# A change to a kernel

A Trainium2 kernel in Tile. Each change is traced through the code before it is run; then its result is given, and at the end why.

## The inputs

From the reference program:

~~~python
D_MODEL = 1024
BATCH = 1
SEQ = 256
DEPTH = 2
HEAD_DIM = 64
N_HEADS_A = 8
N_HEADS_B = 8
N_HEADS_C = 8
N_HEADS_D = 8
MOBA_BLOCK = 256
MOBA_TOPK = 3
MOBA_Q_CHUNK = 32
DILATED_BRANCHES = ((128, 1), (512, 4), (2048, 16))
Q_BLOCK = 128
MLA_Q_RANK = 256
MLA_KV_RANK = 256
MLA_NOPE_DIM = 64
MLA_ROPE_DIM = 32
MLA_V_DIM = 64
ROPE_THETA = 10000.0
REL_BUCKETS = 32
REL_MAX_DIST = 2048
D_FF = 2816
CONV_WIDTH = 3
NORM_EPS = 1e-6
N_EVEN = (DEPTH + 1) // 2
N_ODD = DEPTH // 2
AB_IN = 3 * HEAD_DIM * (N_HEADS_A + N_HEADS_B)
AB_OUT = HEAD_DIM * (N_HEADS_A + N_HEADS_B)
CD_IN = MLA_Q_RANK + MLA_KV_RANK + MLA_ROPE_DIM + 3 * HEAD_DIM * N_HEADS_D
CD_OUT = MLA_V_DIM * N_HEADS_C + HEAD_DIM * N_HEADS_D
N_META = 16
EPS = 1e-6
A_HEADS = 4
A_HEAD_DIM = 64
A_WIDTH = A_HEADS * A_HEAD_DIM
A_DECAY_RANK = 64
A_ICLR_RANK = 64
A_GATE_RANK = 128
A_GN_EPS = 64e-5
A_DECAY_SCALE = 0.6065306597126334
A_TOTAL = 3 * A_WIDTH + 2 * A_DECAY_RANK + 2 * A_ICLR_RANK + A_GATE_RANK
def setup_inputs(seed=0):
    out = dict(first_inputs(seed))
    for name, value in second_inputs(seed + 1).items():
        if name != "x":
            out[name + "_2"] = value
    return out
def setup_inputs(seed=0):
    import zlib
    import numpy as np
    out = dict(_drawn_inputs(seed))
    spreads = {}
    factors = {'mla_q_norm_g': 8.0,
     'ffn_conv_b': 2.738,
     'rw_gn_g_2': 5.429,
     'rw_gn_b_2': 5.88,
     'gl_norm_g_2': 5.336,
     'norm2_g_2': 3.317,
     'final_g_2': 2.76}
    for name, (base, spread) in spreads.items():
        noise = np.random.default_rng([zlib.crc32(name.encode()), seed]).standard_normal(out[name].shape)
        drawn = base * np.exp(spread * noise) if base else spread * noise
        out[name] = jnp.asarray(drawn.astype(out[name].dtype))
    for name, factor in factors.items():
        out[name] = (out[name] * factor).astype(out[name].dtype)
    return out
~~~

## The kernel

This version passes the check below. Parts that the changes do not touch are left out, as marked.

~~~python
import numpy as np
L, S, D, KD = 272, 256, 1024, 8
FF, FFE, NE, CAP = 2816, 1408, 16, 34
def _c(a):
    return np.ascontiguousarray(a)
def _cols(v):
    return np.asarray(v).reshape(-1, 128).T
def _slab(w):
    k, n = w.shape
    return w.reshape(k // 128, 128, n).transpose(1, 0, 2)
def _chunks(w, groups):
    return np.concatenate([_slab(w[:, g]).reshape(128, -1) for g in groups], axis=1)
# ... lines 13 to 38 left out
    return _c(np.concatenate(arrs, axis=1))
def constants():
# ... lines 41 to 64 left out
    oh = np.zeros((32, 384), f32)
    ok = (d >= 0) & (d < S)
    oh[_t5_bucket(np.maximum(d, 0)), np.arange(384)] = ok
    base_a = np.where(ok, 0.0, -1e30)
    mult = (d <= 128).astype(int) + ((d % 4 == 0) & (d <= 512)) + ((d % 16 == 0) & (d <= 2048))
# ... lines 70 to 89 left out
    for dd in range(2):
        f = (lambda a, b: a < b) if dd == 0 else (lambda a, b: a > b)
        g = (lambda a, b: a <= b) if dd == 0 else (lambda a, b: a >= b)
        parts = [g(pq, q64), f(pq, q64)]
# ... lines 94 to 103 left out
    for n in range(5):
        items.append((f"lv{n}", np.where(rev, lv[n, 1], lv[n, 0])))
    items.append(("id32", r32 == q[None]))
    t = np.arange(320)
    items.append(("gs", np.tile(np.concatenate([t % 64 != 0, t % 64 != 63]), (128, 1))))
    out["cst_2"] = _pack(C2, items)
    return out
# ... lines 111 to 117 stand in the diff
    A["xT"] = _c(_slab(_c(x.T)).reshape(128, -1))
    A["metaT"] = _c(_slab(_c(I["meta_2"].T)).reshape(128, -1))
    A["cT"] = _c(_cols(I["c"][0]))
    A["relT"] = _c(I["rel_bias"].T)
    v = []
    for l in range(2):
        v += [_cols(I["ada_b"][l]), _cols(I["mix_pre_g"][l]), _cols(I["mix_post_g"][l]), _cols(I["ffn_pre_g"][l]),
              _cols(I["ffn_post_g"][l])]
        v += [_cols(I["ffn_conv_w"][l][j]) for j in range(3)] + [_cols(I["ffn_conv_b"][l])]
    v += [_cols(I["mla_q_norm_g"][0]), _cols(I["mla_kv_norm_g"][0])]
    A["vec1"] = _c(np.concatenate(v, 1))
    v = []
    for l in range(2):
        g64 = np.asarray(I["gl_norm_g_2"][l])
        v += [_cols(I["norm1_g_2"][l]), _cols(I["rw_shift_2"][l][0]), _cols(I["rw_shift_2"][l][1])]
        v += [_cols(I["rw_w0_2"][l][d]) for d in range(2)] + [_cols(I["rw_a0_2"][l][d]) for d in range(2)]
        v += [_cols(I[n][l]) for n in ("rw_k_k_2", "rw_k_a_2", "rw_r_k_2", "rw_gn_g_2", "rw_gn_b_2", "df_subln_g_2")]
        v += [_cols(I["gl_gate_b_2"][l][d]) for d in range(2)] + [np.concatenate([g64, g64])[:, None]]
        v += [_cols(I["norm2_g_2"][l])]
    v += [_cols(I["final_g_2"])]
    A["vec2"] = _c(np.concatenate(v, 1))
    A["dlam"] = _c(np.broadcast_to(np.asarray(I["df_lam_2"]).reshape(1, 512), (128, 512)))
    sw = []
    for l in range(2):
        gate = np.zeros((128, 256), np.float32)
        for d in range(2):
# ... lines 144 to 150 stand in the diff
    w = lambda n: np.asarray(I[n])[0]
    A["ab_in"] = _c(w("ab_w_in").reshape(8, 128, 6, 512).transpose(2, 1, 0, 3).reshape(6, 128, 4096))
    A["ab_out"] = _c(w("ab_w_out").reshape(8, 128, 2, 512).transpose(2, 1, 0, 3).reshape(2, 128, 4096))
    A["cd_out"] = _c(w("cd_w_out").reshape(8, 128, 2, 512).transpose(2, 1, 0, 3).reshape(2, 128, 4096))
    ci = w("cd_w_in")
    main = np.concatenate([ci[:, :512], ci[:, 544:]], 1)
    A["cd_in"] = _c(main.reshape(8, 128, 4, 512).transpose(2, 1, 0, 3).reshape(4, 128, 4096))
    A["cd_kr"] = _c(_slab(np.concatenate([ci[:, 512:544], ci[:, 528:544], ci[:, 512:528]], 1)).reshape(128, 512))
    uq = w("mla_w_uq").reshape(256, 8, 96)
    uq = np.concatenate([uq, uq[:, :, 80:96], uq[:, :, 64:80]], 2).reshape(256, 1024)
    A["uqkv"] = _c(np.concatenate([_slab(uq).reshape(128, -1), _slab(w("mla_w_ukv")).reshape(128, -1)], 1))
    up = np.asarray(I["ffn_w_up"])
# ... lines 163 to 170 left out
    A["w_in2"] = _c(np.stack([_chunks(np.asarray(I["w_in_2"][l]), W2_GROUPS) for l in range(2)]))
    A["w_out2"] = _c(np.asarray(I["w_out_2"]).reshape(2, 8, 128, 2, 512)[:, MIX_ORDER].transpose(0, 3, 2, 1, 4)
                     .reshape(2, 2, 128, 4096))
    eg = [_r(0, 512), _r(512, 1024), _r(1024, 1408)]
    for n in ("1", "3"):
        e = np.asarray(I[f"e_w{n}_2"]).reshape(2, NE, 8, 128, FFE).transpose(0, 1, 3, 2, 4)
        o = np.empty((2, NE, 128, 8 * FFE), np.float32)
        off = 0
        for g in eg:
            m = 8 * len(g)
            o[..., off:off + m] = e[..., g].reshape(2, NE, 128, m)
            off += m
# ... lines 183 to 188 stand in the diff
WA = 3.0
WB = 2.0
TURNS = 1
DW = 1
SQ = 4
LAG = 4
LT = 1
# ... lines 196 to 219 left out
OP = mybir.AluOpType
AX = mybir.AxisListType
EPS = 1e-6
# ... lines 223 to 246 left out
        for _ in range(TURNS * len(self.q)):
# ... lines 248 to 259 left out
        if gen is not None and gen in self.q:
            self.q.remove(gen)
            self.q.appendleft(gen)
        while self.q and (gen is None or gen in self.q):
# ... lines 264 to 267 left out
class Kit:
    def __init__(self, ctx, tc, A, O):
        self.tc, self.nc, self.A, self.O, self.ctx = tc, tc.nc, A, O, ctx
# ... lines 271 to 274 left out
        self.ps = ctx.enter_context(tc.tile_pool(name="ps", bufs=8, space=bass.MemoryType.PSUM))
# ... lines 276 to 280 left out
        self.ident = self.cst("ident")
        self.ones = self.cst("ones")
# ... lines 283 to 287 left out
    def cst(self, name):
        o, n = CA[name]
        return self.ca[:, o:o + n]
    def bank(self, name="bank"):
        return self.ps.tile([128, 512], F32, name=name, tag="bank")
    def load(self, src, n=4096):
# ... lines 294 to 297 left out
        self.last = self.nc.sync.dma_start(out=t[:, :n], in_=src)
        return t
    def mm(self, out, lhsT, rhs, start=True, stop=True):
        self.nc.tensor.matmul(out, lhsT, rhs, start=start, stop=stop, skip_group_check=True)
    def mm3(self, out, a, b, start=True, stop=True):
        self.mm(out, a[0], b[0], start, False)
        self.mm(out, a[0], b[1], False, False)
        self.mm(out, a[1], b[0], False, stop)
# ... lines 306 to 313 left out
    def units(self, thunks, ahead=1):
        todo, ready = deque(thunks), deque()
        while todo or ready:
            while todo and len(ready) <= ahead:
                src = todo.popleft()()
                ready.append(self.split(src, src.shape[1]))
            yield ready.popleft()
    def cols(self, src, ms, nk=KD, width=512):
# ... lines 322 to 327 left out
    def rows(self, src):
        box = []
        def one(i):
            if not box:
                box.append(self.load(src))
            return box[0].rearrange("p (k n) -> p k n", k=KD)[:, 2 * i:2 * i + 2]
        return [lambda i=i: one(i) for i in range(4)]
    def tr(self, out, in_, n=None):
        k = in_.shape[0]
        self.nc.tensor.transpose(out, in_, self.ident[:k, :k] if n is None else n)
    def tr_mm(self, out, in_, n):
        self.mm(out, in_, n)
    def rstd(self, ps_cols, n, scale, eps=EPS):
        nc = self.nc
        v = self.tiny.tile([128, 24], F32, name="rv")
        nc.vector.tensor_scalar(v[:, :n], ps_cols, scale, eps, op0=OP.mult, op1=OP.add)
# ... lines 344 to 349 stand in the diff
    T0 = 16
    two = lambda t: (t[0], t[1])
    with ExitStack() as cx:
        K.hl = cx.enter_context(tc.tile_pool(name="hl1", bufs=HL1))
# ... lines 354 to 356 left out
        v1 = P1.tile([128, A["vec1"].shape[1]], F32, name="v1")
# ... lines 358 to 360 left out
        work = cx.enter_context(tc.tile_pool(name="wk1", bufs=1))
# ... lines 362 to 389 left out
        def need(l, third):
            g = ADA.get((l, third))
            if g is not None and (l, third) not in MOD:
                if g in fill.q:
                    fill.finish(g)
                else:
                    for _ in g:
                        pass
# ... lines 398 to 402 left out
            return t
        def gate_gain(l, g, s, name):
# ... lines 405 to 430 stand in the diff
                nc.vector.scalar_tensor_tensor(t, x[:, k, T0:], gs[:, k:k + 1], bc, op0=OP.mult, op1=OP.mult)
                nc.scalar.activation(hT[0][:, k], t, AF.Identity, bias=sh[:, k:k + 1])
# ... lines 433 to 440 left out
        def post_norm(st, z, last=False):
            fill(100.0)
            with tc.high_priority(offset=HP1):
                bc = scale_of(st)
                st = K.bank()
                for p in range(4):
                    zs = z[:, 2 * p:2 * p + 2]
                    nc.vector.tensor_tensor(zs, zs, bc[:, None, :].to_broadcast([128, 2, S]), op=OP.mult)
# ... lines 449 to 456 stand in the diff
        def fm(us, hT, emit, n=4, nk=KD):
            for i in range(0, n, 2):
                ps = K.bank()
                if i == 0:
                    w = [next(us), next(us)]
                    for k in range(nk):
                        for a in range(2):
                            K.mm3(ps[:, a * S:a * S + S], (w[a][0][:, k], w[a][1][:, k]), (hT[0][:, k], hT[1][:, k]),
                                  k == 0 and a == 0, k == nk - 1)
                    yield 0.654 * nk
# ... lines 467 to 519 left out
        def pv_heads(h, pr, v, heads, hh, o_ps):
            nk = h + 1
# ... lines 522 to 567 left out
        def even_mixer(hT, oT, cy, bias):
            P = cy.enter_context(tc.tile_pool(name="even", bufs=1))
# ... lines 570 to 601 left out
        def odd_mixer(hT, oT, cy, c1v):
            P = cy.enter_context(tc.tile_pool(name="odd", bufs=1))
# ... lines 604 to 626 left out
            def stick_b(h, G, zs, az):
                m, nk = G * 128, h + 1
# ... lines 629 to 637 left out
            def stick_c(h, js, hh, at, o_ps):
                nk, G = h + 1, len(js)
# ... lines 640 to 651 left out
            def mla_projs():
# ... lines 653 to 655 left out
                def wu(f):
                    if not wbox:
                        wbox.append(K.load(A["uqkv"]))
# ... lines 659 to 663 left out
                                      [:, :, 512 * g:512 * g + 512]) for g in range(2)]
                us = K.units(th)
# ... lines 666 to 675 stand in the diff
                        nc.vector.tensor_scalar(cr[:, c], pv[:, m], v1[:, og + c:og + c + 1], None, op0=OP.mult)
                yield from fm(us, hT, emit)
                w = next(us)
# ... lines 679 to 690 stand in the diff
                nc.vector.tensor_tensor(kf[64:96], t1[:, 0:1].to_broadcast([32, 8, S]),
                                        t1[:, 1:2].to_broadcast([32, 8, S]), op=OP.add)
                yield None
                bc = K.bank()
# ... lines 695 to 701 stand in the diff
                    nc.scalar.activation(cn[0][:, c], cr[:, c], AF.Copy)
                    nc.vector.tensor_tensor(cn[1][:, c], cr[:, c], cn[0][:, c].bitcast(F32), op=OP.subtract)
                yield None
                cq = [t[:, 0:2] for t in cn]
                for g in range(2):
                    w = next(us)
                    for i in range(2):
                        ps = K.bank()
                        for m in range(2):
                            c0 = 256 * i + 128 * m
                            for k in range(2):
                                K.mm3(ps[:, m * S:m * S + S], (w[0][:, k, c0:c0 + 128], w[1][:, k, c0:c0 + 128]),
                                      (cq[0][:, k], cq[1][:, k]), k == 0, k == 1)
                        pv = ps.rearrange("p (m t) -> p m t", m=2)
                        gs = slice(4 * g + 2 * i, 4 * g + 2 * i + 2)
# ... lines 717 to 725 left out
                for c0 in (0, 64):
                    src = ukv(wbox[0])[:, :, :, c0:c0 + 64]
# ... lines 728 to 759 left out
            def z_of(i):
                h, js = STEPS[i]
                G = len(js)
# ... lines 763 to 802 left out
        def conv_ffn(l, hT, gp, cy):
            P = cy.enter_context(tc.tile_pool(name="ffn", bufs=1))
# ... lines 805 to 807 left out
            NC_ = 22
# ... lines 809 to 838 left out
            gs = {}
# ... lines 840 to 883 left out
            last = [(next(us), gs.pop(c)) for c in range(NC_ - LT, NC_)]
# ... lines 885 to 891 left out
        def bias_table(BP, BG, BD):
# ... lines 893 to 900 left out
            gs = BG.tile([16, 384], F32, name="gs")
# ... lines 902 to 907 left out
            src = bass.AP(tensor=ap.tensor, offset=ap.offset, ap=[[1, 128], [384, 16], [1, 256]])
            return hk, src
        for l in range(2):
            with ExitStack() as cm:
# ... lines 912 to 914 left out
                with ExitStack() as cy:
                    MIXW[0] = cy.enter_context(tc.tile_pool(name="mixw", bufs=4))
                    K.widen(cy, f"wm{l}", (EXM0, 0)[l])
                    if l == 0:
                        BP = cy.enter_context(tc.tile_pool(name="bpre", bufs=1))
                        BD = cy.enter_context(tc.tile_pool(name="bdr", bufs=1, space=bass.MemoryType.DRAM))
                        with tc.tile_pool(name="bg", bufs=1) as BG:
# ... lines 922 to 924 left out
                    if l == 0:
                        nst = K.bank()
# ... lines 927 to 929 left out
                    with tc.high_priority(offset=HP1):
                        bc = scale_of(nst)
# ... lines 932 to 949 left out
                src = A["ab_out" if l == 0 else "cd_out"]
                us = K.units(K.cols(src[0], range(4)) + K.cols(src[1], range(4)))
                fill.add(ADA[l, 2])
                nst = out_proj(us, oT, gp, cm.enter_context(tc.tile_pool(name="zp", bufs=1)))
            tap(f"xm{l}", x)
            with ExitStack() as cy:
# ... lines 956 to 959 left out
                with tc.high_priority(offset=HP1):
                    bc = scale_of(nst)
# ... lines 962 to 964 left out
                pre_norm(hT, bc, gs_f, MOD[l, 1][:, 8:16])
                nst = conv_ffn(l, hT, gp_f, cy)
                if l == 0:
                    fill.add(ADA[1, 1])
            tap(f"xf{l}", x)
# ... lines 970 to 980 stand in the diff
    DEC = 0.6065306597126334
    with ExitStack() as c2x:
        P2 = c2x.enter_context(tc.tile_pool(name="p2", bufs=1))
        v2 = P2.tile([128, A["vec2"].shape[1]], F32, name="v2")
# ... lines 985 to 988 left out
        def derive(l, T):
# ... lines 990 to 1000 left out
            ls = T.tile([128, 2, 64], F32, name="lsc")
            for i in range(2):
                nc.vector.tensor_tensor_reduce(ls[:, i], dl[:, 128 * i:128 * i + 64], dl[:, 128 * i + 64:128 * i + 128],
# ... lines 1004 to 1011 left out
            return hw, oma, lam, sbl, sc_
# ... lines 1013 to 1020 stand in the diff
            b = K.bank()
            for t, r, n, c0 in TT3:
                K.tr(b[:, c0:c0 + n], col(t, r).to_broadcast([n, 128]), K.ident if t < 2 else K.ident[96:128, 96:128])
            return b[:, 0:L]
        def bcast_pair(pool, cols):
            w = pool.tile([128, 3, 2, 64], F32, name="bcw")
            nc.vector.tensor_copy(w, cols[:, :, :, None].to_broadcast([128, 3, 2, 64]))
            b = K.bank()
            for t, r, n, c0 in TT3:
                K.tr(b[:, c0:c0 + n], w[r, t].rearrange("p a b -> p (a b)"), K.ident if t < 2 else K.ident[96:128, 96:128])
            return b[:, 0:L]
        def proj(w, c0, n, uT, width):
            ps = K.bank()
            for k in range(KD):
# ... lines 1035 to 1041 stand in the diff
                nc.scalar.activation(dst[0][:, k], t, AF.Copy)
                (nc.gpsimd if k % 3 == 1 else nc.vector).tensor_tensor(dst[1][:, k], t, dst[0][:, k].bitcast(F32),
                                                                        op=OP.subtract)
        def proj3(w, n, uT):
            ps = K.bank()
            for k in range(KD):
                K.mm3(ps[:n, :L], (w[0][:, k], w[1][:, k]), (uT[0][:, k], uT[1][:, k]), k == 0, k == KD - 1)
            return ps
        def mixer(l, mixT, cm, nst):
            H = [slice(0, 64), slice(64, 128)]
            ch = lambda t: t.rearrange("p (c t) -> p c t", t=64)
            c5 = lambda t: t.rearrange("p (c n) -> p c n", c=5)
            M = cm.enter_context(tc.tile_pool(name="mx", bufs=1))
            c2 = M.tile([128, CONST["cst_2"].shape[1]], F32, name="c2")
            nc.sync.dma_start(out=c2, in_=A["cst_2"])
            sw = M.tile([128, 1024], F32, name="sw")
# ... lines 1058 to 1062 left out
            P = cm.enter_context(tc.tile_pool(name="mxp", bufs=1))
# ... lines 1064 to 1068 left out
            gate = P.tile([128, 2, L], F32, name="gate")
# ... lines 1070 to 1083 left out
            def project(R, U, DF, box):
                uT = [U.tile([128, KD, L], F32R, name=f"u{i}") for i in range(2)]
# ... lines 1086 to 1094 left out
                nts = R.tile([128, 3, L], F32, name="nts", tag="SK0")
# ... lines 1096 to 1184 left out
                for hp in range(2):
                    nc.vector.tensor_scalar(kk[:, hp, :L], kT[:, hp, :L], vec(l, "kk", 1, hp), None, op0=OP.mult)
                    sq = R.tile([128, L], F32, name="sqh", tag="og")
# ... lines 1188 to 1194 left out
                for hp in range(2):
                    bc = bcast_pair(R, kr_[:, :12].rearrange("p (t c) -> p t c", t=3)[:, :, 2 * hp:2 * hp + 2])
# ... lines 1197 to 1213 left out
            def directed(R, d, hp, rT, kT, kk, wd, ad, kds):
# ... lines 1215 to 1233 left out
                last = 63 if d == 0 else 0
# ... lines 1235 to 1261 left out
            def gla_decay(R, gq, gk, gad):
                f5 = five(R)
                la, ab = [f5[0], f5[2]], [f5[3], f5[4]]
# ... lines 1265 to 1276 left out
                for d in range(2):
# ... lines 1278 to 1285 left out
                    last = 63 if d == 0 else 0
# ... lines 1287 to 1303 left out
            def chains(R, hp, ob, W_):
# ... lines 1305 to 1329 left out
                T = tl("T", [10, 32], 2)
# ... lines 1331 to 1354 left out
                for lv in range(1, 5):
# ... lines 1356 to 1378 left out
                    T = Tn
# ... lines 1380 to 1382 left out
                ab = [(2, 3), (1, 0)]
# ... lines 1384 to 1472 left out
            def close(R, hp, ob):
# ... lines 1474 to 1487 left out
                bc = bcast_pair(R, r[:, :6].rearrange("p (t c) -> p t c", t=3))
# ... lines 1489 to 1492 left out
            def gla(G):
# ... lines 1494 to 1554 left out
                for hp in range(3):
                    if hp < 2:
# ... lines 1557 to 1568 left out
                        sq = G.tile([128, L], F32, name="gab", bufs=2)
                        nc.scalar.activation(sq, og[:, hp], AF.Square)
                    if hp > 0:
                        h = hp - 1
                        bc = bcast_pair(G, rs[h][:, :6].rearrange("p (t c) -> p t c", t=3))
# ... lines 1574 to 1582 left out
            def diff(E, box):
# ... lines 1584 to 1640 left out
                def sums(h):
                    st = K.bank()
                    sq = E.tile([128, L], F32, name="dsq")
                    nc.scalar.activation(sq, og[:, h], AF.Square)
                    for t, t0 in enumerate((0, 128, 144)):
                        K.mm(st[:, t:t + 1], sq[:, t0:t0 + 128], K.ones[:, 0:1])
                    return K.rstd(st[:, :3], 3, 1.0 / 128)
                def scaled(h, r):
                    bc = bcast_tok(lambda t, p: r[p, t:t + 1], 128)
# ... lines 1650 to 1652 left out
                work = items + ["end"]
# ... lines 1654 to 1683 left out
            with ExitStack() as cr:
                R = cr.enter_context(tc.tile_pool(name="rw", bufs=1))
# ... lines 1686 to 1689 left out
                with ExitStack() as cu:
# ... lines 1691 to 1693 left out
                    U = cu.enter_context(tc.tile_pool(name="mxu", bufs=1))
# ... lines 1695 to 1698 left out
                    fill.finish(box["others"])
                    K.hl = None
# ... lines 1701 to 1707 stand in the diff
                def w_out(c0, n, k0, nk):
                    def f():
                        if not slabs:
# ... lines 1711 to 1783 stand in the diff
                nc.vector.tensor_tensor(aff_s, lv, m[:, :, None].to_broadcast([128, 3, 16]), op=OP.subtract)
                nc.scalar.activation(aff_s, aff_s, AF.Exp)
                s = X.tile([128, 3], F32, name="rsum")
                nc.vector.tensor_reduce(s, aff_s, axis=AX.X, op=OP.add)
                nc.vector.reciprocal(s, s)
                nc.vector.tensor_tensor(aff_s, aff_s, s[:, :, None].to_broadcast([128, 3, 16]), op=OP.mult)
                pa = K.bank()
                K.tr(pa[0:16, 0:128], aff_s[:, 0])
# ... lines 1792 to 1806 stand in the diff
                    src = affT if rnd == 0 else wk
                    nc.vector.max(t8, src)
                    if rnd < 4:
# ... lines 1810 to 1815 stand in the diff
                nc.vector.tensor_tensor_scan(cq, one, gt, 0.0, op0=OP.mult, op1=OP.add)
                nc.vector.tensor_scalar(eq, affT, v34, None, op0=OP.is_equal)
# ... lines 1818 to 1860 stand in the diff
                    w1 = K.load(A["ew1"][l, e, :, off:off + 8 * n], 8 * n)
# ... lines 1862 to 1864 left out
                    for k in range(KD):
                        for i, w in enumerate((w1, w3)):
                            K.mm(pu[64 * i:64 * i + CAP, :n], xs[:, e // 4 % 2, k, CAP * (e % 4):CAP * (e % 4) + CAP], w[:, k * n:(k + 1) * n], start=k == 0,
                                 stop=k == KD - 1)
                    hb = hid[turn[0] % 3]
                    turn[0] += 1
                    nc.scalar.activation(hb[0:CAP, :n], pu[0:CAP, :n], AF.Copy)
                    nc.vector.tensor_copy(hb[64:64 + CAP, :n], pu[64:64 + CAP, :n])
                    pt = K.bank()
                    nf = n // 128
                    for f in range(nf):
                        K.tr(pt[:, 128 * f:128 * f + 128], hb[:, 128 * f:128 * f + 128])
                    pv = pt[:, :n].rearrange("p (f c) -> p f c", f=nf)
# ... lines 1878 to 1883 stand in the diff
                    for f in range(n):
                        for i in range(2):
                            K.mm(py[64 * i:64 * i + CAP, :], hT[:, f0 + f], w[:, f * 1024 + 512 * i:f * 1024 + 512 * i + 512],
                                 start=f0 + f == 0, stop=f0 + f == 10)
                ys = Y.tile([128, 512], F32, name="ys")
                nc.scalar.activation(ys[0:CAP], py[0:CAP], AF.Copy)
                nc.vector.tensor_copy(ys[64:64 + CAP], py[64:64 + CAP])
                for k in range(KD):
                    i = k // 4
                    r = slice(64 * i, 64 * i + CAP)
                    pc = K.bank()
# ... lines 1895 to 1903 stand in the diff
                one_expert(e)
            return nst
# ... lines 1906 to 1918 stand in the diff
                K.widen(ce, f"wx2{l}", EXTRA2)
                K.turn = 0
                tap(f"hm{l}", x)
                st = experts(l, ce, mixT, swr, st)
            tap(f"he{l}", x)
# ... lines 1924 to 1930 stand in the diff
                if k % 4 == 3:
# ... lines 1932 to 1935 left out
        K = Kit(ctx, tc, A, O)
        quiet = lambda name, t: None
        second_block(K, quiet, first_block(K, quiet))
def kernel(**inputs):
    import concourse.bacc as bacc
    from concourse.bass_utils import run_bass_kernel_spmd
    nc = bacc.Bacc("TRN2", target_bir_lowering=False, num_devices=1)
    arrays = {f"in_{k}": v for k, v in prep({k: np.asarray(v) for k, v in inputs.items()}).items()}
    A = {k[3:]: nc.dram_tensor(k, v.shape, F32, kind="ExternalInput").ap() for k, v in arrays.items()}
# ... lines 1945 to 1950 left out
~~~

## The check

Each version is built for the chip and then run in the instruction-level simulator with its race detector on. The run must end, and the outputs must be finite and agree with the reference within bounds. A version can fail by a data race, a semaphore race, a deadlock, NaN or inf, wrong values, a read of memory that it has not written, or a refusal by the build. The simulator fills memory that was never written with NaN and refuses most reads of bytes that still belong to an earlier tile. Tile gives a tile its slot at its first write; tiles of one tag take their slots in the order in which the code first writes them, while other ready work may be reordered; a deadlock over slots is found when the kernel is built. The race detector takes semaphore waits and drains, with what follows from them, as order. Queue order serves between TensorE's matmuls and transposes, except in the row-tile case below; on another engine it does not order a compute instruction's write after an earlier compute instruction's read, whatever the distance. It also counts as data races, when nothing orders them, two engines on one PSUM bank and 32-partition quadrant, reads included; two matmuls from different row tiles of one tiling mode into one bank and quadrant; and two Pool instructions in which different Q7 cores both read or both write the same 16 partitions, the cores being counted from each operand's start partition. A wait on an engine's compute instruction covers its earlier compute instructions. Most reads of SBUF or PSUM bytes last written under another tensor's name are refused, padding included.

## Change 1, to the kernel above

~~~diff
--- before.py
+++ after.py
@@ -111,7 +111,7 @@
 CONST = constants()
 V1 = dict(ada=0, mpre=48, mpost=56, fpre=64, fpost=72, cw=80, cb=212, n=256)
 V2 = dict(n1=0, sh=8, w0=26, a0=30, kk=34, ka=36, rk=38, gng=40, gnb=42, sub=44, gb=45, gn=47, n2=48, n=56)
-SW = dict(wup=0, aup=256, gup=512, gate=768, router=1024, n=1152)
+SW = dict(wup=0, aup=256, gup=512, gate=768, router=1024, sel=1168, n=1184)
 def prep(I):
     A = dict(CONST)
     x = np.asarray(I["x"])[0]
@@ -144,7 +144,8 @@
             gate[16 * d:16 * d + 16, 128 * d:128 * d + 128] = I["gl_gate_up_2"][l][d]
         sw.append(np.concatenate([np.asarray(I["rw_w_up_2"][l]).reshape(128, 256),
                                   np.asarray(I["rw_a_up_2"][l]).reshape(128, 256), I["rw_g_up_2"][l], gate,
-                                  _slab(np.asarray(I["router_2"][l])).reshape(128, -1)], 1))
+                                  _slab(np.asarray(I["router_2"][l])).reshape(128, -1), np.zeros((128, 16), np.float32),
+                                  np.tile(np.eye(32, 16, dtype=np.float32), (4, 1))], 1))
     A["sw"] = _c(np.stack(sw))
     A["ada"] = _c(np.asarray(I["ada_w"]).reshape(2, 4, 2, 128, 3, 2048).transpose(0, 4, 1, 3, 2, 5)
                   .reshape(2, 3, 4, 128, 4096))
@@ -183,6 +184,7 @@
         A[f"ew{n}"] = o
     A["ew2"] = _c(np.asarray(I["e_w2_2"]).reshape(2, NE, 11, 128, D).transpose(0, 1, 3, 2, 4))
     return A
+OX = 2
 FD = 3.0
 FG = 0.1
 FB = 0.1
@@ -344,6 +346,15 @@
         r = self.tiny.tile([128, 24], F32, name="rr")
         nc.gpsimd.tensor_tensor(r[:, :n], v[:, :n], self.cst("half")[:, :n], op=OP.pow)
         return r
+    def add_squares(self, st, k, sq):
+        j = 32 * (k % 4)
+        self.mm(st[j:j + 32, :sq.shape[1]], self.ones[:, 0:32], sq, start=k < 4, stop=k >= 4)
+    def token_sums(self, st, tiles, g4):
+        self.nc.scalar.activation(g4, st[:, :g4.shape[1]], AF.Copy)
+        out = self.bank()
+        for t, t0 in enumerate(tiles):
+            self.mm(out[:, t:t + 1], g4[:, t0:t0 + 128], self.ones[:, 0:1], start=t == 0)
+        return out
 def first_block(K, tap):
     tc, nc, A, fill = K.tc, K.nc, K.A, K.fill
     x = K.x
@@ -405,26 +416,25 @@
             t = P1.tile([128, KD], F32, name=name)
             nc.vector.tensor_tensor(t, s, vec(l, g, 8), op=OP.mult)
             return t
-        def sums(st, sq, first, last):
-            for h in range(2):
-                K.mm(st[:, h:h + 1], sq[:, 128 * h:128 * h + 128], K.ones[:, 0:1], start=first and h == 0, stop=last)
         def spread(r):
             bc = K.bank()
             for h in range(2):
                 K.tr(bc[:, 128 * h:128 * h + 128], r[:, h:h + 1].to_broadcast([128, 128]), K.ident)
             return bc[:, 0:S]
+        def squares():
+            return work.tile([128, 2, S], F32, name="sq2", bufs=SQ)
         def pair_sums(st, p, src, dve=False):
-            sq = work.tile([128, 2, S], F32, name="sq2", bufs=SQ)
+            sq = squares()
             if dve:
                 nc.vector.tensor_tensor(sq, src, src, op=OP.mult)
             else:
                 nc.scalar.activation(sq, src, AF.Square)
             for i in range(2):
-                sums(st, sq[:, i], p == i == 0, p == 3 and i == 1)
+                K.add_squares(st, 2 * p + i, sq[:, i])
         def x_pair(p):
             return x[:, 2 * p:2 * p + 2, T0:]
         def scale_of(st):
-            return spread(K.rstd(st[:, 0:2], 2, 1.0 / D))
+            return spread(K.rstd(K.token_sums(st, (0, 128), squares()[:, 0])[:, 0:2], 2, 1.0 / (32 * D)))
         def pre_norm(hT, bc, gs, sh):
             for k in range(KD):
                 t = work.tile([128, S], F32, name="h0", bufs=3)
@@ -449,8 +459,8 @@
                     (nc.vector if p % 2 == 1 else nc.gpsimd).tensor_tensor(x_pair(p), x_pair(p), zs, op=OP.add)
                     if last:
                         for k in (2 * p, 2 * p + 1):
-                            sq = work.tile([128, 2, S], F32, name="sq2", bufs=SQ).rearrange("p a b -> p (a b)")[:, :L]
-                            square_sums(K, sq, st, k, k == 0, k == KD - 1)
+                            sq = squares().rearrange("p a b -> p (a b)")[:, :L]
+                            square_sums(K, sq, st, k)
                     else:
                         pair_sums(st, p, x_pair(p))
             return st
@@ -666,10 +676,9 @@
                 og = 2 * V1["n"]
                 cr = WO.tile([128, 4, S], F32, name="cr")
                 sq = []
-                st = K.bank("mst")
                 def emit(i, ps):
                     pv = ps.rearrange("p (m t) -> p m t", m=2)
-                    sq.append(work.tile([128, 2, S], F32, name="sq2", bufs=SQ))
+                    sq.append(squares())
                     nc.scalar.activation(sq[i], pv, AF.Square)
                     for m in range(2):
                         c = 2 * i + m
@@ -679,12 +688,15 @@
                 kp = K.bank()
                 for k in range(KD):
                     K.mm3(kp[:64, :S], (w[0][:, k], w[1][:, k]), (hT[0][:, k], hT[1][:, k]), k == 0, k == 7)
+                p4, st = K.bank(), K.bank()
                 for c in range(4):
-                    for h in range(2):
-                        K.mm(st[:, 2 * (c // 2) + h:2 * (c // 2) + h + 1], sq[c // 2][:, c % 2, 128 * h:128 * h + 128],
-                             K.ones[:, 0:1], start=c == 0 and h == 0, stop=c % 2 == 1)
+                    K.mm(p4[32 * c:32 * c + 32, :S], K.ones[:, 0:32], sq[c // 2][:, c % 2])
+                g4 = squares()[:, 0]
+                nc.scalar.activation(g4, p4[:, :S], AF.Copy)
+                for h in range(2):
+                    K.mm(st[:, 2 * h:2 * h + 2], g4[:, 128 * h:128 * h + 128], K.cst("hb"), start=h == 0)
                 yield 4.0
-                r = K.rstd(st[:, 0:4], 4, 1.0 / 256)
+                r = K.rstd(st[:, 0:4], 4, 1.0 / (32 * 256))
                 t1 = WO.tile([32, 2, S], F32, name="kr1", bufs=1)
                 nc.vector.tensor_tensor(t1[:, 0], kp[0:32, :S], rope[0:32], op=OP.mult)
                 nc.vector.tensor_tensor(t1[:, 1], kp[32:64, :S], rope[32:64], op=OP.mult)
@@ -695,7 +707,7 @@
                 for part in range(2):
                     for h in range(2):
                         c = 2 * part + h
-                        K.tr(bc[:, 128 * c:128 * c + 128], r[:, c:c + 1].to_broadcast([128, 128]), K.ident)
+                        K.tr(bc[:, 128 * c:128 * c + 128], r[:, 2 * h + part:2 * h + part + 1].to_broadcast([128, 128]), K.ident)
                 for c in range(4):
                     b = bc[:, S * (c // 2):S * (c // 2) + S]
                     nc.vector.tensor_tensor(cr[:, c], cr[:, c], b, op=OP.mult)
@@ -970,11 +982,9 @@
         fill.finish()
         K.hl = None
         return nst
-def square_sums(K, sq, st, k, first, last):
-    nc = K.nc
-    nc.scalar.activation(sq, K.x[:, k], AF.Square)
-    for t, t0 in enumerate((0, 128, 144)):
-        K.mm(st[:, t:t + 1], sq[:, t0:t0 + 128], K.ones[:, 0:1], start=first and t == 0, stop=last)
+def square_sums(K, sq, st, k):
+    K.nc.scalar.activation(sq, K.x[:, k], AF.Square)
+    K.add_squares(st, k, sq)
 def second_block(K, tap, st=None):
     tc, nc, A, fill = K.tc, K.nc, K.A, K.fill
     x = K.x
@@ -1013,8 +1023,8 @@
         lam_init = lambda l: 0.8 - 0.6 * math.exp(-0.3 * l)
         with tc.tile_pool(name="p2d", bufs=1) as T2:
             derived = [derive(l, T2) for l in range(2)]
-        def token_scale(st):
-            r = K.rstd(st[:, 0:3], 3, 1.0 / D)
+        def token_scale(st, g4):
+            r = K.rstd(K.token_sums(st, (0, 128, 144), g4)[:, 0:3], 3, 1.0 / (32 * D))
             return bcast_tok(lambda t, p: r[p, t:t + 1], 128)
         TT3 = ((0, slice(0, 128), 128, 0), (1, slice(0, 128), 128, 128), (2, slice(96, 128), 32, 240))
         def bcast_tok(col, width):
@@ -1035,7 +1045,7 @@
                 K.mm(ps[:n, :L], w[:, k * width + c0:k * width + c0 + n], uT[:, k], start=k == 0, stop=k == KD - 1)
             return ps
         def norm_split(nts, gcols, dst, st):
-            bc = token_scale(st)
+            bc = token_scale(st, nts[:, 0])
             for k in range(KD):
                 t = nts[:, k % 3]
                 nc.vector.scalar_tensor_tensor(t, x[:, k], gcols[:, k:k + 1], bc, op0=OP.mult, op1=OP.mult)
@@ -1701,7 +1711,9 @@
                 E = cr.enter_context(tc.tile_pool(name="fi", bufs=1))
                 K.hl = cr.enter_context(tc.tile_pool(name="hl3", bufs=2))
                 mh, ml = (E.tile([128, 7, L], F32R, name=n) for n in ("mh", "ml"))
-                def halves(k, i):
+                SLOT = [1, 0, 1, 2, 3, 4, 5, 6]
+                def halves(k):
+                    i = SLOT[k]
                     nc.scalar.activation(mh[:, i], mixT[:, k], AF.Copy)
                     nc.vector.tensor_tensor(ml[:, i], mixT[:, k], mh[:, i].bitcast(F32), op=OP.subtract)
                 slabs = []
@@ -1711,73 +1723,72 @@
                             slabs.extend(K.load(A["w_out2"][l, h]) for h in range(2))
                         return slabs[c0 // 512].rearrange("p (k n) -> p k n", k=KD)[:, k0:k0 + nk, c0 % 512:c0 % 512 + n]
                     return f
-                us = K.units([w_out(256 * i, 256, k0, nk) for k0, nk in ((0, 4), (4, 3)) for i in range(4)]
-                             + [w_out(512 * h, 512, 7, 1) for h in range(2)])
-                def add_out(ks):
-                    for i in range(4):
+                us = K.units([w_out(256 * i, 256, 0, 4) for i in range(4)] + [w_out(256 * i, 256, 4, 3) for i in range(OX)]
+                             + [w_out(256 * i, 256, 7, 1) for i in range(OX)]
+                             + [w_out(256 * i, 256, 4, 4) for i in range(OX, 4)])
+                def add_out(ks, parts, st=None):
+                    for i in parts:
                         w = next(us)
                         for m in (2 * i, 2 * i + 1):
                             ps = K.bank()
                             c = slice(128 * (m % 2), 128 * (m % 2) + 128)
                             for n, k in enumerate(ks):
-                                K.mm3(ps[:, :L], (w[0][:, n, c], w[1][:, n, c]), (mh[:, k - 1], ml[:, k - 1]), n == 0,
+                                s_ = SLOT[k]
+                                K.mm3(ps[:, :L], (w[0][:, n, c], w[1][:, n, c]), (mh[:, s_], ml[:, s_]), n == 0,
                                       n == len(ks) - 1)
                             nc.vector.tensor_tensor(x[:, m], x[:, m], ps[:, :L], op=OP.add)
+                            if st is not None:
+                                square_sums(K, E.tile([128, L], F32, name="gab", bufs=2), st, m)
                             yield 0.35 * len(ks)
                 def out_first():
                     yield from box["diff"]
                     for k in (2, 3, 4, 5):
-                        halves(k, k - 1)
+                        halves(k)
                     yield 0.0
-                    yield from add_out((2, 3, 4, 5))
+                    yield from add_out((2, 3, 4, 5), range(4))
                     yield from gg
                     for k in (6, 7, 1):
-                        halves(k, k - 1)
+                        halves(k)
                     yield 0.0
-                    yield from add_out((6, 7, 1))
+                    yield from add_out((6, 7, 1), range(OX))
                 gg = fill.add(gla(E))
                 fill.add(out_first())
                 ob1 = K.bank("yacc")
                 weave([chains(R, 0, ob1, WB), close(R, 1, ob0)])
                 weave([close(R, 0, ob1)])
                 fill.finish()
-                halves(0, 0)
+                halves(0)
                 st = K.bank()
-                for h in range(2):
-                    w = next(us)
-                    for m in range(4 * h, 4 * h + 4):
-                        ps = K.bank()
-                        c = slice(128 * (m % 4), 128 * (m % 4) + 128)
-                        K.mm3(ps[:, :L], (w[0][:, 0, c], w[1][:, 0, c]), (mh[:, 0], ml[:, 0]))
-                        nc.vector.tensor_tensor(x[:, m], x[:, m], ps[:, :L], op=OP.add)
-                        square_sums(K, E.tile([128, L], F32, name="gab", bufs=2), st, m, m == 0, m == 7)
+                for _ in add_out((0,), range(OX), st):
+                    pass
+                for _ in add_out((6, 7, 1, 0), range(OX, 4), st):
+                    pass
                 K.hl = None
             return st
         def experts(l, ce, uT, swr, st):
             E = ce.enter_context(tc.tile_pool(name="ex", bufs=1))
             hid = [E.tile([128, 512], F32, name=f"hid{i}") for i in range(3)]
-            for t in hid:
-                nc.vector.memset(t, 0.0)
             utok = E.tile([128, 2, D], F32, name="utok")
-            utl = E.tile([16, D], F32, name="utl")
+            utl = E.tile([128, 256], F32, name="utl")
             aff_s = E.tile([128, 3, 16], F32, name="aff")
             affT = E.tile([16, L], F32, name="affT")
             slT = E.tile([16, L], F32, name="slT")
             oh = E.tile([128, 3, NE, CAP], F32, name="oh")
             with ExitStack() as ct:
                 X = ct.enter_context(tc.tile_pool(name="exr", bufs=1))
-                bc = token_scale(st)
+                bc = token_scale(st, X.tile([128, L], F32, name="g4"))
                 lt = K.bank()
                 for k in range(KD):
                     nc.vector.scalar_tensor_tensor(uT[:, k], x[:, k], vec(l, "n2", 8)[:, k:k + 1], bc, op0=OP.mult,
                                                    op1=OP.mult)
-                    K.mm(lt[0:16, :L], swr[:, 16 * k:16 * k + 16], uT[:, k], start=k == 0, stop=k == KD - 1)
+                    j = 32 * (k % 4)
+                    K.mm(lt[j:j + 32, :L], swr[:, 16 * k:16 * k + 32], uT[:, k], start=k < 4, stop=k >= 4)
                 tap(f"u2{l}", uT)
-                ls = X.tile([16, L], F32, name="rls")
-                nc.scalar.activation(ls, lt[0:16, :L], AF.Copy)
+                ls = X.tile([128, L], F32, name="rls")
+                nc.scalar.activation(ls, lt[:, :L], AF.Copy)
                 lg = K.bank()
                 for t, t0 in enumerate((0, 128, 144)):
-                    K.tr(lg[:, 16 * t:16 * t + 16], ls[:, t0:t0 + 128])
+                    K.mm(lg[:, 16 * t:16 * t + 16], ls[:, t0:t0 + 128], swr[:, 144:160], start=t == 0)
                 lv = lg[:, 0:48].rearrange("p (t e) -> p t e", t=3)
                 m = X.tile([128, 3], F32, name="rm")
                 nc.vector.tensor_reduce(m, lv, axis=AX.X, op=OP.max)
@@ -1792,15 +1803,18 @@
                 K.tr(pa[0:16, 128:256], aff_s[:, 1])
                 K.tr(pa[0:16, 240:272], aff_s[96:128, 2], K.ident[96:128, 96:128])
                 nc.scalar.activation(affT, pa[0:16, :L], AF.Copy)
+                pl = K.bank()
                 for q in range(2):
-                    pus = [K.bank() for _ in range(3)]
+                    pus = [K.bank() for _ in range(2)]
                     for k in range(4):
-                        kk_ = 4 * q + k
-                        for t, n in ((0, 128), (1, 128), (2, 16)):
-                            K.tr(pus[t][:n, 128 * k:128 * k + 128], uT[:, kk_, 128 * t:128 * t + n])
-                    nc.scalar.activation(utok[:, 0, 512 * q:512 * q + 512], pus[0], AF.Copy)
-                    nc.scalar.activation(utok[:, 1, 512 * q:512 * q + 512], pus[1], AF.Copy)
-                    nc.scalar.activation(utl[:, 512 * q:512 * q + 512], pus[2][0:16], AF.Copy)
+                        for t in range(2):
+                            K.tr(pus[t][:, 128 * k:128 * k + 128], uT[:, 4 * q + k, 128 * t:128 * t + 128])
+                    for t in range(2):
+                        nc.scalar.activation(utok[:, t, 512 * q:512 * q + 512], pus[t], AF.Copy)
+                for k in range(KD):
+                    j = 32 * (k % 4)
+                    K.tr_mm(pl[j:j + 32, 128 * (k // 4):128 * (k // 4) + 128], uT[:, k, 240:272], K.ident)
+                nc.scalar.activation(utl, pl[:, 0:256], AF.Copy)
                 wk = X.tile([16, L], F32, name="wk")
                 t8 = X.tile([16, 8], F32, name="t8")
                 for rnd in range(5):
@@ -1810,6 +1824,10 @@
                         nc.vector.match_replace(wk, t8, src, -1.0)
                 v34 = t8[:, 1:2]
                 gt, eq, cq = (X.tile([16, L], F32, name=n) for n in ("rgt", "req", "rcq"))
+                slz = X.tile([16, 4, 2, 16], F32, name="slz")
+                nc.gpsimd.memset(slz, 0.0)
+                for t in hid:
+                    nc.gpsimd.memset(t, 0.0)
                 one = X.tile([16, L], F32, name="rone")
                 nc.gpsimd.memset(one, 1.0)
                 nc.vector.tensor_scalar(gt, affT, v34, None, op0=OP.is_gt)
@@ -1818,43 +1836,37 @@
                 nc.vector.tensor_tensor_scan(slT, one, eq, cq[:, L - 1:L], op0=OP.mult, op1=OP.add)
                 nc.vector.tensor_tensor(slT, slT, eq, op=OP.mult)
                 nc.vector.copy_predicated(slT, gt.bitcast(I32), cq)
+                nc.gpsimd.tensor_copy(slz[:, :, 1], slT[:, None, 256:272].to_broadcast([16, 4, 16]))
                 ps = K.bank()
                 K.tr(ps[:, 0:16], slT[:, 0:128])
                 K.tr(ps[:, 16:32], slT[:, 128:256])
-                K.tr(ps[0:16, 32:48], slT[:, 256:272])
+                K.tr(ps[:, 32:48], slz.rearrange("p a b n -> p (a b n)"))
                 io = K.cst("iota")
                 sl_ = X.tile([128, 3, 16], F32, name="st")
-                nc.vector.tensor_copy(sl_[:, 0:2], ps[:, 0:32].rearrange("p (t e) -> p t e", t=2))
-                nc.vector.tensor_copy(sl_[0:16, 2], ps[0:16, 32:48])
+                nc.vector.tensor_copy(sl_, ps[:, 0:48].rearrange("p (t e) -> p t e", t=3))
                 for g in range(4):
                     gs = slice(4 * g, 4 * g + 4)
-                    for t, n in ((0, 128), (1, 128), (2, 16)):
-                        nc.vector.tensor_tensor(oh[:n, t, gs], io[:n, None, :].to_broadcast([n, 4, CAP]),
-                                                sl_[:n, t, gs, None].to_broadcast([n, 4, CAP]), op=OP.is_equal)
+                    for t in range(3):
+                        nc.vector.tensor_tensor(oh[:, t, gs], io[:, None, :].to_broadcast([128, 4, CAP]),
+                                                sl_[:, t, gs, None].to_broadcast([128, 4, CAP]), op=OP.is_equal)
             Y = ce.enter_context(tc.tile_pool(name="exw", bufs=2))
             xs = uT.rearrange("p k n -> p (k n)").rearrange("p (g k n) -> p g k n", g=2, k=KD)
             widths = (512, 512, 384)
             def gather(g):
                 for k0, n in ((0, 3), (3, 3), (6, 2)):
                     pg = K.bank()
+                    hot = [oh[:, t, 4 * g:4 * g + 4].rearrange("p e c -> p (e c)") for t in range(3)]
                     for k in range(n):
-                        o = pg[:, 136 * k:136 * k + 136]
-                        for t, m in ((0, 128), (1, 128), (2, 16)):
-                            src = utok[:, t] if t < 2 else utl
-                            K.mm(o, src[:, 128 * (k0 + k):128 * (k0 + k) + 128],
-                                 oh[:m, t, 4 * g:4 * g + 4].rearrange("p e c -> p (e c)"), start=t == 0, stop=t == 2)
+                        for t in range(2):
+                            K.mm(pg[:, 136 * k:136 * k + 136], utok[:, t, 128 * (k0 + k):128 * (k0 + k) + 128], hot[t],
+                                 start=t == 0, stop=False)
+                    for k in range(n):
+                        j, o = 32 * ((k0 + k) % 4), 128 * ((k0 + k) // 4)
+                        K.mm(pg[:, 136 * k:136 * k + 136], utl[j:j + 32, o:o + 128], hot[2][j:j + 32], start=False)
                     nc.scalar.activation(xs[:, g % 2, k0:k0 + n], pg[:, :136 * n].rearrange("p (k n) -> p k n", k=n), AF.Copy)
             turn = [0]
             nst = K.bank("nst")
             def one_expert(e):
-                sp = K.bank()
-                K.mm(sp[:, :L], K.ident[0:16, e:e + 1].to_broadcast([16, 128]), slT)
-                ap = K.bank()
-                K.mm(ap[:, :L], K.ident[0:16, e:e + 1].to_broadcast([16, 128]), affT)
-                ab = Y.tile([128, L], F32, name="ab")
-                nc.scalar.activation(ab, ap[:, :L], AF.Copy)
-                pe = Y.tile([128, L], F32, name="pe")
-                nc.vector.scalar_tensor_tensor(pe, sp[:, :L], K.cst("iotap"), ab, op0=OP.is_equal, op1=OP.mult)
                 hT = Y.tile([128, 11, CAP], F32, name="hT")
                 off = 0
                 for j, n in enumerate(widths):
@@ -1878,6 +1890,14 @@
                     sl = Y.tile([128, 4, CAP], F32, name="sl")
                     nc.scalar.activation(sl[:, :nf], pv[:, :, 0:CAP], AF.Silu)
                     nc.vector.tensor_tensor(hT[:, 4 * j:4 * j + nf], sl[:, :nf], pv[:, :, 64:64 + CAP], op=OP.mult)
+                sp = K.bank()
+                K.mm(sp[:, :L], K.ident[0:16, e:e + 1].to_broadcast([16, 128]), slT)
+                ap = K.bank()
+                K.mm(ap[:, :L], K.ident[0:16, e:e + 1].to_broadcast([16, 128]), affT)
+                ab = Y.tile([128, L], F32, name="ab")
+                nc.scalar.activation(ab, ap[:, :L], AF.Copy)
+                pe = Y.tile([128, L], F32, name="pe")
+                nc.vector.scalar_tensor_tensor(pe, sp[:, :L], K.cst("iotap"), ab, op0=OP.is_equal, op1=OP.mult)
                 py = K.bank()
                 for f0, n in ((0, 4), (4, 4), (8, 3)):
                     w = K.load(A["ew2"][l, e, :, f0:f0 + n].rearrange("p f n -> p (f n)"), n * 1024)
@@ -1895,9 +1915,9 @@
                     K.mm(pc[:, :L], ys[r, 128 * (k % 4):128 * (k % 4) + 128], pe[r])
                     nc.vector.tensor_tensor(x[:, k], x[:, k], pc[:, :L], op=OP.add)
                     if e == NE - 1 and k > 0:
-                        square_sums(K, Y.tile([128, L], F32, name="nsq"), nst, k - 1, k == 1, False)
+                        square_sums(K, Y.tile([128, L], F32, name="nsq"), nst, k - 1)
                 if e == NE - 1:
-                    square_sums(K, Y.tile([128, L], F32, name="nsq"), nst, KD - 1, False, True)
+                    square_sums(K, Y.tile([128, L], F32, name="nsq"), nst, KD - 1)
             for e in range(NE):
                 if e % 4 == 0:
                     gather(e // 4)
@@ -1906,13 +1926,13 @@
         if st is None:
             st = K.bank()
             for k in range(KD):
-                square_sums(K, P2.tile([128, L], F32, name="nsq"), st, k, k == 0, k == KD - 1)
+                square_sums(K, P2.tile([128, L], F32, name="nsq"), st, k)
         for l in range(2):
             with ExitStack() as ce:
                 MT = ce.enter_context(tc.tile_pool(name="mt", bufs=1))
                 mixT = MT.tile([128, KD, L], F32, name="mixT")
-                swr = MT.tile([128, 128], F32, name="swr")
-                nc.sync.dma_start(out=swr, in_=A["sw"][l, :, 1024:1152])
+                swr = MT.tile([128, 160], F32, name="swr")
+                nc.sync.dma_start(out=swr, in_=A["sw"][l, :, SW["router"]:])
                 with ExitStack() as cq:
                     st = mixer(l, mixT, cq, st)
                 tap(f"mix{l}", mixT)
@@ -1924,7 +1944,7 @@
         with ExitStack() as cf:
             F = cf.enter_context(tc.tile_pool(name="fin", bufs=1))
             o = F.tile([128, KD, S], F32, name="o")
-            bc = token_scale(st)
+            bc = token_scale(st, F.tile([128, L], F32, name="g4"))
             for k in range(KD):
                 nc.vector.scalar_tensor_tensor(o[:, k], x[:, k, 16:], v2[:, 2 * V2["n"] + k:2 * V2["n"] + k + 1],
                                                bc[:, 16:], op0=OP.mult, op1=OP.mult)
~~~

### Trace

1. Hunks in order.
   - `SW` and `sw`: 16 zero columns and a tiled 32x16 eye; `n=1184`.
   - `OX = 2`.
   - `add_squares` and `token_sums`: sums in four 32-partition strips of one bank, then a `g4` copy and a second bank.
   - First block: `squares()` (tag `sq2`, 4 slots), `scale_of`, `post_norm`.
   - MLA: `p4`, `st`, `g4`, `hb`; columns of `r` reordered.
   - `square_sums` now calls `add_squares`, without `first` and `last`; `token_scale`: new `g4` argument, for which `norm_split` passes `nts[:, 0]`.
   - `out_first`: `SLOT`, new unit order, `add_out` with parts.
   - `experts`: `utl` becomes [128, 256], `lt` uses strips, selection matmul, `pl`, `slz`, `oh` on 128 rows, `gather` split in two loops.
   - `one_expert`: `sp`/`ap` moved; `swr` widened to 160; final `g4`.

2. `sw`. Router occupies 1024..1151, zeros 1152..1167, eye 1168..1183. `swr` starts at 1024, so its eye is at 144..159, as `swr[:, 144:160]` reads. For k=7 the slice is 112..143, and its last 16 columns are zeros. The total is 1184, as `n` says.

3. `add_squares`. k=0 writes partitions 0..31 with start, k=3 writes 96..127 with start, k=4 adds into 0..31, and k=7 adds into 96..127. Does one start clear another's bits? The Trainium skill's PSUM page confines the clear to the bank and the quadrants written, and each strip is one quadrant. All four use 128 contraction rows, so they are different column tiles, not row tiles. Every partition of `st` is written before the `g4` copy.

4. `token_sums`. Each strip holds its sum 32 times, so the ones column yields 32 times the total, and `1.0 / (32 * D)` cancels it. At t=0 start clears the bank; t=1 and t=2 find clear bits in other columns and overwrite. Token starts 0, 128, 144 end at 271. In the first block, 0 and 128 cover S=256.

5. Is `sq2` short of slots? In MLA `sq` holds two tiles and `g4` a third, of four. In `scale_of` the squares have already been consumed by matmuls issued earlier. In `post_norm` the flattened 512 columns hold L=272.

6. MLA. Strips 0 and 1 are the q chunks, 2 and 3 the kv chunks. With `hb` selecting halves, column `2 * h + part` is what the transposes read. The table line for `hb` is left out; the scale 1/(32*256) is consistent.

7. `out_first`. Units run: four of (0,4), two of (4,3), two of (7,1), two of (4,4). Consumption: (2,3,4,5) over 0..3; (6,7,1) over 0..1; (0,) over 0..1; (6,7,1,0) over 2..3. These agree, with w index n matching positions 4..7. Slot 1 serves k=2 and then k=0; `halves(0)` comes after `fill.finish()`, and Tile orders the overwrite after the matmul readers. `square_sums` sees m=0..7 in order.

8. Router. `lt` columns 16..31 of each strip carry the next k's weights, finite numbers; the eye's rows 16..31 are zero, so they vanish. k=0..3 start, k=4..7 add. The selection sums four strips into 16 columns.

9. `utl`. `uT[:, k, 240:272]` as stationary and the identity as moving give 32 by 128 outputs. k=0 and k=4 share strip 0 in columns 0..127 and 128..255. The later start clears bits only, and nothing accumulates, so the data stays. All 256 columns over 128 partitions are written before the copy.

10. `slz`. Row 32a+16+n holds token 256+n; rows 32a..32a+15 are zero, the value that the passing code gives an unselected token, so tokens 240..255 are not doubled. The memset precedes the copy on Pool, and Tile adds the dependency. `sl_` and `oh` are now written on all 128 rows. The `hid` memsets precede the first `hb` write in `one_expert`.

11. `gather`, first trip k0=0, n=3. The first loop writes with full 128-row operands: k=0 columns 0..135, k=1 136..271, k=2 272..407, one bank `pg`. The second loop issues
`K.mm(pg[:, 136 * k:136 * k + 136], utl[j:j + 32, o:o + 128], hot[2][j:j + 32], start=False)`.
k=0: j=0, rows 0..31. k=1: j=32, rows 32..63. k=2: j=64, rows 64..95. Each has contraction 32 and output 128 partitions, so all four quadrants of the one bank.

12. Does anything order these three? They are adjacent on TensorE in one loop; no other engine's result stands between them. The TensorE page places row tiles by the operands' start partition and says that tiles in different row groups run concurrently. The PSUM page reports that two writes from different row tiles of one mode into one bank and quadrant raise the collision error, and that software must keep them apart. Tile leaves two TensorE instructions to queue order, which the check does not accept across row tiles. Disjoint columns do not help, because the count is by bank and quadrant. The second trip (k0=3) has j=96, 0, 32; the last (k0=6) has j=64, 96. Every trip has such a pair.

13. A second fault in the same loops: k=0, t=0 starts, then k=1, t=0 starts again in the same bank and clears the bits over all of it; k=2 does the same. The tail for k=0 and k=1 then finds clear bits and overwrites the sums of tokens 0..255 with the tail alone. Only k=2 accumulates. The values would be wrong but finite.

14. Remaining places. `sp`, `ap`, `ab`, `pe` move later in `one_expert` but still before `pe[r]` is read. `norm_split` takes `nts[:, 0]` as `g4`, read by matmuls before the k=0 write into it, which Tile orders. The final `g4` is [128, L], written before use.

15. Two faults remain, both in `gather` and on every schedule. The row-tile conflict arises while the run is under the race detector, at the first gather; the lost partial sums show when outputs are compared. The forecast is a data race in PSUM, with wrong values as the next possibility.

Verdict before the run: it fails with a data race (chance of passing: 4 in 100).

### Result

The version failed with a data race.

~~~text
PsumBankConflict: PSUM bank conflict (core 0): PE WRITE(bank_11702) and the earlier PE WRITE(bank_11702) both use PSUM bank 6, partitions 0-31, and nothing orders them: the earlier instruction is PE instruction #7394 and engine PE is only synchronized with PE instructions through #7387. PSUM collision: two Tensor Engine matmuls from different row tiles (stationary operands at SBUF partitions 0 and 32, tiling mode 32x128) write the same PSUM bank quadrant (partitions 0-127 and 0-127) without ordering. The PE array runs different row tiles of one tiling mode concurrently; on trn2 this is NRT error 1004 (PSUM_COLLISION) at 4 or more fp32 columns per matmul and silently wrong sums at 1-2 columns.
Prior Instruction I-11709 :  PE Matmult wait:S[Activation_49]>=786 out=[dt.float32@bank_11702_set:[[512, 128], [1, 136]]] in=[dt.float32@oh_11563_set+1088:[[1632, 32], [1, 136]], dt.float32@utl_11559_set:[[256, 32], [1, 128]]] start_tensor_calc=False stop_tensor_calc=True tile_size=(32, 128) tile_position=(0, 0) 
Current Instruction I-11710 :  PE Matmult out=[dt.float32@bank_11702_set+136:[[512, 128], [1, 136]]] in=[dt.float32@oh_11563_set+53312:[[1632, 32], [1, 136]], dt.float32@utl_11559_set+8192:[[256, 32], [1, 128]]] start_tensor_calc=False stop_tensor_calc=True tile_size=(32, 128) tile_position=(32, 0) 
~~~

## Trying a fix

Steps 12 and 13 found it: PE #7394 (I-11710, row tile 32) and I-11709 (row tile 0) meet in bank 6. A repair can give each row tile its own bank, keeping the strips, and issue one start per bank so that the tails accumulate.

~~~diff
--- before.py
+++ after.py
@@ -1854,15 +1854,19 @@
             widths = (512, 512, 384)
             def gather(g):
-                for k0, n in ((0, 3), (3, 3), (6, 2)):
-                    pg = K.bank()
-                    hot = [oh[:, t, 4 * g:4 * g + 4].rearrange("p e c -> p (e c)") for t in range(3)]
-                    for k in range(n):
+                pgs = [K.bank() for _ in range(4)]
+                hot = [oh[:, t, 4 * g:4 * g + 4].rearrange("p e c -> p (e c)") for t in range(3)]
+                for j, pg in enumerate(pgs):
+                    for h in range(2):
+                        k = j + 4 * h
                         for t in range(2):
-                            K.mm(pg[:, 136 * k:136 * k + 136], utok[:, t, 128 * (k0 + k):128 * (k0 + k) + 128], hot[t],
-                                 start=t == 0, stop=False)
-                    for k in range(n):
-                        j, o = 32 * ((k0 + k) % 4), 128 * ((k0 + k) // 4)
-                        K.mm(pg[:, 136 * k:136 * k + 136], utl[j:j + 32, o:o + 128], hot[2][j:j + 32], start=False)
-                    nc.scalar.activation(xs[:, g % 2, k0:k0 + n], pg[:, :136 * n].rearrange("p (k n) -> p k n", k=n), AF.Copy)
+                            K.mm(pg[:, 136 * h:136 * h + 136], utok[:, t, 128 * k:128 * k + 128], hot[t],
+                                 start=h == 0 and t == 0, stop=False)
+                for h in range(2):
+                    for j, pg in enumerate(pgs):
+                        K.mm(pg[:, 136 * h:136 * h + 136], utl[32 * j:32 * j + 32, 128 * h:128 * h + 128],
+                             hot[2][32 * j:32 * j + 32], start=False)
+                xg = xs[:, g % 2].rearrange("p (h k) n -> p h k n", h=2)
+                for j, pg in enumerate(pgs):
+                    nc.scalar.activation(xg[:, :, j], pg[:, :272].rearrange("p (h n) -> p h n", h=2), AF.Copy)
             turn = [0]
             nst = K.bank("nst")
~~~

Chunks j and j+4 share strip j, so each bank now sees full-row matmuls and one 32-row tile only, the order that bcast_tok already uses. One start clears each bank; the second half overwrites on clear bits and both tails add. Four open banks plus nst make five of eight. The remaining risk is wrong values elsewhere in the change, which the race ended before comparing, for example through the left-out table line of hb. Chance of passing: 85 in 100.

The patched version passed the check.

The run confirms that the conflict is gone and that the outputs agree. The single start per bank was not tested alone, and the patched version was not run on a chip. It cures the fault, keeps the strips and gives up only the three trips of one open bank. "PE #7394 (I-11710" is wrong: #7394 is the earlier I-11709. "Five of eight" is wrong too: `nst` is first written after the last gather, so it holds no slot yet.

## Why change 1 failed

Different row tiles of one tiling mode may not write one bank and quadrant unordered, disjoint columns included; the message and the Trainium skill's PSUM page say so. Before the change every tail was 16 rows of `utl` from partition 0, so a bank met one short row tile, and each chunk's sum ended before the next start.

A chip would be harmed: the page measured error 1004 at four or more fp32 columns, and here there are 136.

The trace in hindsight. The forecast was right, and step 12 decided it. Step 8 is worded falsely, without effect on the forecast: it speaks of `lt` columns 16..31, but in `lt[j:j + 32, :L]` the columns are tokens. It is partitions 16..31 of each strip that hold products with the next k's weights (zeros for k=7), and the eye's zero rows drop them.

Step 13's second fault, `start=t == 0` clearing earlier chunks' bits, follows from the code and the PSUM page, but its effect was not run because the conflict came first. The patched version lacks it: `start=h == 0 and t == 0` starts once per bank, ahead of all the bank's sums. Step 6 rests on the left-out table line for `hb`, as it says itself.

To carry over. When a matmul's contraction is cut to a strip of rows, list the operands' start partition for every matmul that writes the same PSUM bank, and check that no two different row tiles of one tiling mode write one bank and quadrant with only queue order between them. Count the starts per bank and quadrant too when several column groups stay open there.
